# Keeping the low halves of the input-projection weights in DRAM across token blocks, with a third low-half buffer and a rebalanced work pool

A Trainium2 kernel in Tile, reviewed for correctness before it was run.

## The reference

~~~python
import jax, jax.numpy as jnp
from jax import lax
import numpy as np
D_MODEL = 1024
BATCH = 1
SEQ = 2048
DEPTH = 1
N_META = 16
CHUNK = 64
N_PAD = CHUNK - N_META
DN_HEADS = 4
DN_DK = 128
DN_DV = 128
CONV_K = 4
GLA_HEADS = 4
GLA_DK = 64
GLA_DV = 128
GLA_RANK = 16
GLA_NORMALIZER = 16.0
D_FF = 4 * D_MODEL
EPS = 1e-6
DN_QK = DN_HEADS * DN_DK
DN_V = DN_HEADS * DN_DV
GLA_QK = GLA_HEADS * GLA_DK
GLA_V = GLA_HEADS * GLA_DV
MIX_WIDTH = DN_V + GLA_V
SPLITS = (DN_QK, DN_QK, DN_V, DN_V, DN_HEADS, DN_HEADS, GLA_QK, GLA_QK, GLA_V, GLA_V, GLA_RANK)
IN_WIDTH = DN_QK * 2 + DN_V * 2 + DN_HEADS * 2 + GLA_QK * 2 + GLA_V * 2 + GLA_RANK
kernel_name = "hymba_gdn_gla_hybrid"
def rmsnorm(x, g):
    xf = x.astype(jnp.float32)
    y = xf * lax.rsqrt(jnp.mean(xf * xf, axis=-1, keepdims=True) + EPS)
    return (y * g.astype(jnp.float32)).astype(x.dtype)
def l2norm(x):
    xf = x.astype(jnp.float32)
    return xf * lax.rsqrt(jnp.sum(xf * xf, axis=-1, keepdims=True) + EPS)
def causal_conv(x, w):
    K = w.shape[0]
    T = x.shape[1]
    xp = jnp.pad(x, ((0, 0), (K - 1, 0), (0, 0)))
    y = xp[:, 0:T] * w[0]
    for i in range(1, K):
        y = y + xp[:, i:i + T] * w[i]
    return y
def to_head_chunks(x, n_heads):
    B, T, W = x.shape
    return x.reshape(B, T // CHUNK, CHUNK, n_heads, W // n_heads).transpose(0, 3, 1, 2, 4)
def scalar_chunks(x):
    B, T, H = x.shape
    return x.reshape(B, T // CHUNK, CHUNK, H).transpose(0, 3, 1, 2)
def from_head_chunks(o):
    B, H, N, C, d = o.shape
    return o.transpose(0, 2, 3, 1, 4).reshape(B, N * C, H, d)
def gated_delta_chunked(q, k, v, beta, g):
    B, H, N, C, dk = q.shape
    dv = v.shape[-1]
    q = q * (dk ** -0.5)
    gc = jnp.cumsum(g, axis=-1)
    tril = jnp.tril(jnp.ones((C, C), dtype=bool))
    strict = jnp.tril(jnp.ones((C, C), dtype=bool), -1)
    decay = jnp.exp(jnp.where(tril, gc[..., :, None] - gc[..., None, :], -jnp.inf))
    kb = k * beta[..., None]
    a = jnp.einsum('bhncd,bhnsd->bhncs', kb, k) * decay
    m = jnp.eye(C, dtype=jnp.float32) + jnp.where(strict, a, 0.0)
    rhs = jnp.concatenate([v * beta[..., None], kb * jnp.exp(gc)[..., None]], axis=-1)
    sol = lax.linalg.triangular_solve(m, rhs, left_side=True, lower=True, unit_diagonal=True)
    u = sol[..., :dv]
    w = sol[..., dv:]
    attn = jnp.einsum('bhncd,bhnsd->bhncs', q, k) * decay
    qg = q * jnp.exp(gc)[..., None]
    kd = k * jnp.exp(gc[..., -1:] - gc)[..., None]
    glast = jnp.exp(gc[..., -1])
    def step(S, xs):
        u_c, w_c, attn_c, qg_c, kd_c, gl_c = xs
        v_new = u_c - jnp.einsum('bhcd,bhde->bhce', w_c, S)
        o = jnp.einsum('bhcd,bhde->bhce', qg_c, S) + jnp.einsum('bhcs,bhse->bhce', attn_c, v_new)
        S = S * gl_c[..., None, None] + jnp.einsum('bhcd,bhce->bhde', kd_c, v_new)
        return S, o
    xs = (jnp.moveaxis(u, 2, 0), jnp.moveaxis(w, 2, 0), jnp.moveaxis(attn, 2, 0),
          jnp.moveaxis(qg, 2, 0), jnp.moveaxis(kd, 2, 0), jnp.moveaxis(glast, 2, 0))
    S0 = jnp.zeros((B, H, dk, dv), jnp.float32)
    _, o = lax.scan(step, S0, xs)
    return jnp.moveaxis(o, 0, 2)
def gla_chunked(q, k, v, g):
    B, H, N, C, dk = q.shape
    dv = v.shape[-1]
    q = q * (dk ** -0.5)
    b = jnp.cumsum(g, axis=-2)
    bref = b[..., C // 2:C // 2 + 1, :]
    qi = q * jnp.exp(b - bref)
    ki = k * jnp.exp(bref - b)
    tril = jnp.tril(jnp.ones((C, C), dtype=bool))
    A = jnp.where(tril, jnp.einsum('bhncd,bhnsd->bhncs', qi, ki), 0.0)
    o_intra = jnp.einsum('bhncs,bhnse->bhnce', A, v)
    qg = q * jnp.exp(b)
    kd = k * jnp.exp(b[..., -1:, :] - b)
    glast = jnp.exp(b[..., -1, :])
    def step(S, xs):
        qg_c, kd_c, v_c, gl_c = xs
        o = jnp.einsum('bhcd,bhde->bhce', qg_c, S)
        S = S * gl_c[..., None] + jnp.einsum('bhcd,bhce->bhde', kd_c, v_c)
        return S, o
    xs = (jnp.moveaxis(qg, 2, 0), jnp.moveaxis(kd, 2, 0), jnp.moveaxis(v, 2, 0), jnp.moveaxis(glast, 2, 0))
    S0 = jnp.zeros((B, H, dk, dv), jnp.float32)
    _, o_inter = lax.scan(step, S0, xs)
    return o_intra + jnp.moveaxis(o_inter, 0, 2)
def hybrid_layer(x, valid, norm1_g, w_in, conv_w, a_log, dt_bias, dn_norm_g,
                 gla_w2, gla_b, gla_norm_g, w_out, norm2_g, w_up, w_down):
    B, T, _ = x.shape
    vmask = valid[None, :, None]
    h = jnp.where(vmask, rmsnorm(x, norm1_g), 0).astype(x.dtype)
    proj = h @ w_in
    offs = [0]
    for s in SPLITS:
        offs.append(offs[-1] + s)
    (dq, dk_, dv, dz, db, da, gq, gk, gv, gr, glr) = [proj[..., offs[i]:offs[i + 1]] for i in range(len(SPLITS))]
    qkv = jax.nn.silu(causal_conv(jnp.concatenate([dq, dk_, dv], axis=-1), conv_w))
    q_dn = l2norm(to_head_chunks(qkv[..., :DN_QK], DN_HEADS))
    k_dn = l2norm(to_head_chunks(qkv[..., DN_QK:2 * DN_QK], DN_HEADS))
    v_dn = to_head_chunks(qkv[..., 2 * DN_QK:], DN_HEADS).astype(jnp.float32)
    beta = jax.nn.sigmoid(db.astype(jnp.float32))
    g_dn = -jnp.exp(a_log.astype(jnp.float32)) * jax.nn.softplus(da.astype(jnp.float32) + dt_bias.astype(jnp.float32))
    g_dn = jnp.where(vmask, g_dn, 0.0)
    o_dn = from_head_chunks(gated_delta_chunked(q_dn, k_dn, v_dn, scalar_chunks(beta), scalar_chunks(g_dn)))
    o_dn = rmsnorm(o_dn, dn_norm_g) * jax.nn.silu(dz.reshape(B, T, DN_HEADS, DN_DV).astype(jnp.float32))
    o_dn = o_dn.reshape(B, T, DN_V)
    g_gla = jax.nn.log_sigmoid((glr @ gla_w2 + gla_b).astype(jnp.float32)) / GLA_NORMALIZER
    g_gla = jnp.where(vmask, g_gla, 0.0)
    o_gla = gla_chunked(to_head_chunks(gq, GLA_HEADS).astype(jnp.float32),
                        to_head_chunks(gk, GLA_HEADS).astype(jnp.float32),
                        to_head_chunks(gv, GLA_HEADS).astype(jnp.float32),
                        to_head_chunks(g_gla, GLA_HEADS))
    o_gla = rmsnorm(from_head_chunks(o_gla), gla_norm_g) * jax.nn.silu(gr.reshape(B, T, GLA_HEADS, GLA_DV).astype(jnp.float32))
    o_gla = o_gla.reshape(B, T, GLA_V)
    mix = jnp.concatenate([o_dn, o_gla], axis=-1).astype(x.dtype)
    x = x + mix @ w_out
    h2 = rmsnorm(x, norm2_g)
    x = x + jnp.square(jax.nn.relu(h2 @ w_up)) @ w_down
    return x
def setup_inputs(seed: int = 0) -> dict:
    key = jax.random.key(seed)
    ks = jax.random.split(key, 20)
    f32 = jnp.float32
    x = jax.random.normal(ks[0], (BATCH, SEQ, D_MODEL), f32)
    meta_tokens = jax.random.normal(ks[1], (N_META, D_MODEL), f32)
    norm1_g = 1.0 + 0.02 * jax.random.normal(ks[2], (DEPTH, D_MODEL), f32)
    w_in = jax.random.normal(ks[3], (DEPTH, D_MODEL, IN_WIDTH), f32) * D_MODEL ** -0.5
    conv_w = jax.random.normal(ks[4], (DEPTH, CONV_K, 2 * DN_QK + DN_V), f32) * CONV_K ** -0.5
    a_log = jnp.log(jax.random.uniform(ks[5], (DEPTH, DN_HEADS), f32, 1.0, 16.0))
    dt = jnp.exp(jax.random.uniform(ks[6], (DEPTH, DN_HEADS), f32, math_log(0.001), math_log(0.1)))
    dt_bias = dt + jnp.log(-jnp.expm1(-dt))
    dn_norm_g = 1.0 + 0.02 * jax.random.normal(ks[7], (DEPTH, DN_DV), f32)
    gla_w2 = jax.random.normal(ks[8], (DEPTH, GLA_RANK, GLA_QK), f32) * GLA_RANK ** -0.5
    gla_b = 0.01 * jax.random.normal(ks[9], (DEPTH, GLA_QK), f32)
    gla_norm_g = 1.0 + 0.02 * jax.random.normal(ks[10], (DEPTH, GLA_DV), f32)
    w_out = jax.random.normal(ks[11], (DEPTH, MIX_WIDTH, D_MODEL), f32) * MIX_WIDTH ** -0.5
    norm2_g = 1.0 + 0.02 * jax.random.normal(ks[12], (DEPTH, D_MODEL), f32)
    w_up = jax.random.normal(ks[13], (DEPTH, D_MODEL, D_FF), f32) * D_MODEL ** -0.5
    w_down = jax.random.normal(ks[14], (DEPTH, D_FF, D_MODEL), f32) * D_FF ** -0.5
    final_norm_g = 1.0 + 0.02 * jax.random.normal(ks[15], (D_MODEL,), f32)
    return {"x": x, "meta_tokens": meta_tokens, "norm1_g": norm1_g, "w_in": w_in, "conv_w": conv_w,
            "a_log": a_log, "dt_bias": dt_bias, "dn_norm_g": dn_norm_g, "gla_w2": gla_w2, "gla_b": gla_b,
            "gla_norm_g": gla_norm_g, "w_out": w_out, "norm2_g": norm2_g, "w_up": w_up, "w_down": w_down,
            "final_norm_g": final_norm_g}
def math_log(v):
    return float(np.log(v))
def reference(x, meta_tokens, norm1_g, w_in, conv_w, a_log, dt_bias, dn_norm_g, gla_w2, gla_b,
              gla_norm_g, w_out, norm2_g, w_up, w_down, final_norm_g):
    B = x.shape[0]
    pad = jnp.zeros((B, N_PAD, D_MODEL), x.dtype)
    meta = jnp.broadcast_to(meta_tokens.astype(x.dtype)[None], (B, N_META, D_MODEL))
    h = jnp.concatenate([pad, meta, x], axis=1)
    T = h.shape[1]
    valid = jnp.arange(T) >= N_PAD
    for l in range(DEPTH):
        h = hybrid_layer(h, valid, norm1_g[l], w_in[l], conv_w[l], a_log[l], dt_bias[l], dn_norm_g[l],
                         gla_w2[l], gla_b[l], gla_norm_g[l], w_out[l], norm2_g[l], w_up[l], w_down[l])
    return rmsnorm(h, final_norm_g)[:, CHUNK:]
_drawn_inputs = setup_inputs
def setup_inputs(seed=0):
    import zlib
    import numpy as np
    out = dict(_drawn_inputs(seed))
    spreads = {}
    factors = {'dn_norm_g': 7.003,
     'gla_b': 8.0,
     'gla_norm_g': 6.291,
     'norm2_g': 3.431,
     'final_norm_g': 2.85}
    for name, (base, spread) in spreads.items():
        noise = np.random.default_rng([zlib.crc32(name.encode()), seed]).standard_normal(out[name].shape)
        drawn = base * np.exp(spread * noise) if base else spread * noise
        out[name] = __import__('jax').numpy.asarray(drawn.astype(out[name].dtype))
    for name, factor in factors.items():
        out[name] = (out[name] * factor).astype(out[name].dtype)
    return out
~~~

## The kernel before

This version passed the check below.

Parts that the change does not touch are left out, as marked.

~~~python
from contextlib import ExitStack
import numpy as np
import concourse.bass as bass
import concourse.tile as tile
from concourse import mybir
from concourse._compat import with_exitstack
F32 = mybir.dt.float32
F32R = mybir.dt.float32r
I32 = mybir.dt.int32
AF = mybir.ActivationFunctionType
ALU = mybir.AluOpType
PSUM = bass.MemoryType.PSUM
DRAM = bass.MemoryType.DRAM
D = 1024
SEQ = 2048
NMETA = 16
EPS = 1e-6
TB = 512
NB = SEQ // TB
C = 128
NCH = SEQ // C
NK = D // 128
NTOK = 390
NEG = -1.0e30
HP = 300
SH = 2.0**-24
# ... lines 27 to 34 left out
def hybrid_kernel(ctx: ExitStack, tc: tile.TileContext, I: dict, out: bass.AP):
    nc = tc.nc
    V, A, G, T = nc.vector, nc.scalar, nc.gpsimd, nc.tensor
    cp = ctx.enter_context(tc.tile_pool(name="const", bufs=1))
    dp = ctx.enter_context(tc.tile_pool(name="scratch", bufs=1, space=DRAM))
    mmp = ctx.enter_context(tc.tile_pool(name="mmp", bufs=4, space=PSUM))
    wp = ctx.enter_context(tc.tile_pool(name="wts", bufs=2))
    wstack = ctx.enter_context(ExitStack())
    wk = wstack.enter_context(tc.tile_pool(name="work", bufs=2))
    def const(name, shape, src=None, dt=F32):
        t = cp.tile(shape, dt, name=name)
        if src is not None:
            nc.sync.dma_start(out=t, in_=src)
        return t
    ident = const("ident", [128, 128])
    ones = const("ones", [128, 128])
    G.memset(ones, 1.0)
    def mm(name):
        return mmp.tile([128, 512], F32, name=name, tag="mm")
    def h4(t):
        return t.rearrange("p (h c) -> p h c", h=4)
    def t512(name):
        return wk.tile([128, 512], F32, name=name, tag="t512", bufs=4)
    def k4(name, q=wk):
        return q.tile([128, D], F32, name=name, tag="k4", bufs=4)
    def av(name, dt=F32, q=wk):
        return q.tile([128, TB + 4], dt, name=name, tag="av", bufs=8)
    def act(name, q=wk):
        hi = q.tile([128, TB], F32R, name=f"{name}h", tag="ah", bufs=8)
        lo = q.tile([128, TB], F32R, name=f"{name}l", tag="al", bufs=8)
        return hi, lo
    def rsqrt(pool, name, ss, p, n, scale, eps, r=None):
        u = pool.tile([128, n], F32, name=f"{name}_u", tag=f"rsu{n}")
        V.tensor_scalar(out=u[:p], in0=ss, scalar1=scale, scalar2=eps, op0=ALU.mult, op1=ALU.add)
        if r is None:
            r = pool.tile([128, n], F32, name=f"{name}_r", tag=f"rsr{n}")
        G.tensor_tensor(out=r[:p], in0=u[:p], in1=mhalf[:p, 0:n], op=ALU.pow)
        return r
    mhalf = const("mhalf", [128, 16])
    G.memset(mhalf, -0.5)
    def wchunk(src, n, q=wp, eng=V):
        raw = wp.tile([128, 2, 512], F32, name="wraw", tag="wr", bufs=3)
        nc.sync.dma_start(out=raw[:, :, 0:n], in_=src)
        hi = q.tile([128, 2, 512], F32R, name="whi", tag="wh")
        lo = q.tile([128, 2, 512], F32R, name="wlo", tag="wl")
        with tc.high_priority(offset=HP):
            A.copy(out=hi[:, :, 0:n], in_=raw[:, :, 0:n])
            eng.tensor_tensor(
                out=lo[:, :, 0:n], in0=raw[:, :, 0:n], in1=hi[:, :, 0:n].bitcast(F32), op=ALU.subtract
            )
        return raw, hi, lo
    def split(src, hi, lo, scale=None):
        if scale is None:
            A.copy(out=hi, in_=src)
            V.tensor_tensor(out=lo, in0=src, in1=hi.bitcast(F32), op=ALU.subtract)
        else:
            A.activation(out=hi, in_=src, func=AF.Copy, scale=scale)
            V.scalar_tensor_tensor(out=lo, in0=src, scalar=scale, in1=hi.bitcast(F32), op0=ALU.mult, op1=ALU.subtract)
    def mm3(o, a, b, first, last):
        (ah, al), (bh, bl) = a, b
        T.matmul(o, lhsT=ah, rhs=bh, start=first, stop=False)
        T.matmul(o, lhsT=ah, rhs=bl, start=False, stop=False)
        T.matmul(o, lhsT=al, rhs=bh, start=False, stop=last)
    qkv_d = [dp.tile([128, 12, TB], F32, name=f"qkv_d{b}") for b in range(NB)]
    gv_d = [dp.tile([4, 128, 512], F32, name=f"gv_d{b}") for b in range(NB)]
    gate_d = [dp.tile([4, 128, 1024], F32, name=f"gate_d{b}") for b in range(NB)]
    gla_d = [dp.tile([128, 6, TB], F32, name=f"gla_d{b}") for b in range(NB)]
    gcr_d = [dp.tile([16, 128], F32, name=f"gcr_d{b}") for b in range(NB)]
    gcm_d = dp.tile([4, NMETA], F32, name="gcm_d")
    mix_d = [dp.tile([128, 8, TB], F32, name=f"mix_d{b}") for b in range(NB)]
    xs_d = [dp.tile([128, NK, TB], F32, name=f"xs_d{i}") for i in range(2)]
    sq_d = [dp.tile([128, 16, TB], F32, name=f"sq_d{i}") for i in range(7)]
    scan = ctx.enter_context(ExitStack())
    bps = scan.enter_context(tc.tile_pool(name="bps", bufs=4, space=PSUM))
    bp = scan.enter_context(tc.tile_pool(name="scan", bufs=1))
    def ps(name):
        return bps.tile([128, 512], F32, name=name, tag="ps")
    tri = bp.tile([128, 128], F32, name="tri")
    madd = bp.tile([128, 128], F32, name="madd")
    mint = bp.tile([128, 128], I32, name="mint")
    beta = [bp.tile([128, 4, 4], F32, name=f"beta{b}") for b in range(NB)]
    gct = [bp.tile([128, 4, 4], F32, name=f"gct{b}") for b in range(NB)]
    beta_m = bp.tile([NMETA, 1, 4], F32, name="beta_m")
    gct_m = bp.tile([NMETA, 1, 4], F32, name="gct_m")
    S = bp.tile([128, 4, 128], F32, name="S")
    Sg = bp.tile([128, 4, 128], F32, name="Sg")
    G.memset(Sg, 0.0)
    kqv_m = bp.tile([128, 12, NMETA], F32, name="kqv_m")
    gla_m = bp.tile([128, 4, NMETA], F32, name="gla_m")
    gv_m = bp.tile([NMETA, 512], F32, name="gv_m")
    def phase_a(b, kc, late=None):
        convw, tails, g1, ealog, dtb, w2, gb, rmask = kc
        meta = b == 0
        def log1p(e, p, shape, tag):
            q = t512("l1p") if shape == [512] else wk.tile([128] + shape, F32, name="l1p", tag=tag)
            V.tensor_scalar(out=q[:p], in0=e, scalar1=LOG1P[-1], scalar2=None, op0=ALU.mult)
            for ck in LOG1P[-2::-1]:
                yield False
                V.scalar_tensor_tensor(out=q[:p], in0=q[:p], scalar=ck, in1=e, op0=ALU.add, op1=ALU.mult)
            return q
        hT = {}
        def normless(k):
            if k not in hT:
                xk = t512("xk")
                nc.sync.dma_start(out=xk, in_=I["xT"][b, k])
# ... lines 140 to 142 left out
        rt = wk.tile([128, 4], F32, name="rt", tag="rt")
        rb = wk.tile([128, 512], F32, name="rb", tag="rb", bufs=1)
        if meta:
            hm = wk.tile([128, NK, 32], F32, name="hm", tag="hm", bufs=1)
# ... lines 147 to 151 left out
            eq = wk.tile([128, 2, NMETA], F32, name="eq", tag="eq", bufs=1)
        def stats():
            if late is not None:
                late(0)
            ss = wk.tile([128, 4], F32, name="ss", tag="ss")
            for t in range(4):
                xt = k4("xt")
                r0 = b * TB + t * 128
                nc.sync.dma_start(out=xt, in_=I["x"][r0 : r0 + 128, :])
                A.activation(out=xt, in_=xt, func=AF.Square, accum_out=ss[:, t : t + 1])
            rsqrt(wk, "n1", ss, 128, 4, 1.0 / D, EPS, rt)
            pb = mm("rstd_bc")
            for t in range(4):
                dg = wk.tile([128, 128], F32, name="dg", tag="dg")
                G.tensor_scalar(out=dg, in0=ident, scalar1=rt[:, t : t + 1], scalar2=None, op0=ALU.mult)
                T.matmul(pb[:, t * 128 : (t + 1) * 128], lhsT=ones, rhs=dg, start=True, stop=True)
            A.copy(out=rb, in_=pb)
            if meta:
                xm = k4("xm")
                G.memset(xm, 0.0)
                for q in range(4):
                    nc.sync.dma_start(out=xm[32 * q : 32 * q + NMETA, :], in_=I["meta"])
                ssm = wk.tile([128, 1], F32, name="ssm", tag="ssm", bufs=1)
                A.activation(out=xm, in_=xm, func=AF.Square, accum_out=ssm)
                rm = rsqrt(wk, "n1m", ssm, 128, 1, 1.0 / D, EPS)
                for half in range(2):
                    c0 = 64 * half
                    V.tensor_tensor(
                        out=eq[:, half, :], in0=ident[:, c0 : c0 + NMETA], in1=ident[:, c0 + 32 : c0 + 32 + NMETA], op=ALU.add
                    )
                V.tensor_scalar(out=eq, in0=eq, scalar1=rm, scalar2=None, op0=ALU.mult)
        stages = []
        def step(between):
            for job in list(stages):
                if between or not job[1]:
                    job[1] = next(job[0], None)
                    if job[1] is None:
                        stages.remove(job)
        def group(src, n, chan, evac, on_done, meta_n=0, on_meta=None, mid=None):
            banks = [mm("pa") for _ in range(4)]
            pm = ps("pmeta") if meta_n else None
            mh = meta_n // 2
            for kk in range(4):
                raw, wh, wl = wchunk(src[kk], n, eng=G if kk in (1, 2) else V)
                for j in range(4):
                    for k2 in range(2):
                        k = 2 * kk + k2
                        js = slice(j * 128, (j + 1) * 128)
                        h = normless(k)
                        w = (wh[:, k2, 0:n], wl[:, k2, 0:n])
                        if chan:
                            mm3(banks[j], [x[:, js] for x in w], h, k == 0, k == NK - 1)
                        else:
                            mm3(banks[j][:, 0:n], [x[:, js] for x in h], w, k == 0, k == NK - 1)
                step(False)
                for q in range(4 if meta_n else 0):
                    half, k2 = divmod(q, 2)
                    T.matmul(
                        pm[32 * q : 32 * q + 32, 0:mh],
                        lhsT=hm[:, 2 * kk + k2, :],
                        rhs=raw[:, k2, half * mh : (half + 1) * mh],
                        start=kk == 0,
                        stop=kk == 3,
                    )
            if mid is not None:
                mid()
            if meta_n:
                sb = k4("msb")
                V.tensor_copy(out=sb[:, 0:mh], in_=pm[:, 0:mh])
                po = ps("pmeta2")
# ... lines 222 to 235 left out
        def scalars(sm, p, nt, bt, gc, gcr):
            w = [128, nt, 4]
            def tl(name):
                return wk.tile(w, F32, name=name, tag="sm4", bufs=8)
# ... lines 240 to 258 left out
            row = wk.tile([16, 128], F32, name="gcrow", tag="gcrow", bufs=1)
            V.tensor_copy(out=row[0:n, 0:p], in_=pr[0:n, 0:p])
            nc.sync.dma_start(out=gcr, in_=row[0:n, 0:p])
        def gla_decay(sm, p, nt, dst, done=None):
# ... lines 263 to 265 left out
            for t in range(nt):
                T.transpose(pt[0:16, t * 128 : t * 128 + p], sm[:p, t, 8:24], ident[:p, :p])
            glrT = k4("glrT")[0:16]
            A.copy(out=glrT[:, 0:n], in_=pt[0:16, 0:n])
            for j in range(2):
# ... lines 271 to 278 left out
                l = yield from log1p(e[:, 0:n], 128, [512] if n == 512 else [n], f"l1p_{n}")
                V.scalar_tensor_tensor(out=x[:, 0:n], in0=x[:, 0:n], scalar=0.0, in1=l[:, 0:n], op0=ALU.min, op1=ALU.subtract)
                V.tensor_tensor_scan(out=dst[j], data0=rmask[:, 0:n], data1=x[:, 0:n], initial=0.0, op0=ALU.mult, op1=ALU.add)
            if done is not None:
                done()
        sm = wk.tile([128, 4, 24], F32, name="sm", tag="sm")
# ... lines 285 to 296 left out
        def decays():
            bb = k4("bb").rearrange("p (j c) -> p j c", j=2)
            jobs = [
                scalars(sm, 128, 4, beta[b], gct[b], gcr_d[b]),
                gla_decay(sm, 128, 4, [bb[:, 0, :], bb[:, 1, :]], lambda: nc.sync.dma_start(out=gla_d[b][:, 4:6, :], in_=bb)),
            ]
            if meta:
                jobs.append(scalars(smm, NMETA, 1, beta_m, gct_m, gcm_d))
                jobs.append(gla_decay(smm, NMETA, 1, [gla_m[:, 2, :], gla_m[:, 3, :]]))
# ... lines 306 to 322 left out
        def conv_group(i):
            def meta_c(pm):
# ... lines 325 to 328 left out
                y = wk.tile([128, 4, NMETA], F32, name="ym", tag="ym")
                z = wk.tile([128, 4, NMETA], F32, name="zm", tag="zm")
# ... lines 331 to 344 left out
            def evac_c(j, pt):
                raw = av("craw")
                V.tensor_tensor(out=raw[:, 3 : TB + 3], in0=pt, in1=rb, op=ALU.mult)
                return raw
            def done_c(j, raw):
                m = 4 * i + j
                V.tensor_copy(out=raw[:, 0:3], in_=tails[:, m, :])
                V.tensor_copy(out=tails[:, m, :], in_=raw[:, TB : TB + 3])
                y = t512("cy")
                A.activation(out=y, in_=raw[:, 0:TB], func=AF.Copy, scale=convw[:, m, 0:1])
                for q in range(1, 4):
                    V.scalar_tensor_tensor(
                        out=y, in0=raw[:, q : q + TB], scalar=convw[:, m, q : q + 1], in1=y, op0=ALU.mult, op1=ALU.add
                    )
                th = t512("cth")
                A.activation(out=th, in_=y, func=AF.Tanh, scale=0.5)
                V.scalar_tensor_tensor(out=y, in0=th, scalar=1.0, in1=y, op0=ALU.add, op1=ALU.mult)
                nc.sync.dma_start(out=qkv_d[b][:, m, :], in_=y)
            group(I["wch"][i], 512, True, evac_c, done_c, 512 if meta else 0, meta_c)
        if meta:
            smm = wk.tile([128, 1, 24], F32, name="smm", tag="smm", bufs=1)
            raw_m = wk.tile([128, 12, NMETA + 3], F32, name="raw_m", tag="raw_m", bufs=1)
            G.memset(raw_m, 0.0)
        group(I["wtk"][0], NTOK, False, evac_tok, done_t0, NTOK if meta else 0, meta_t0, stats)
        if late is not None:
            late(1)
        decays()
        for i in range(3):
            conv_group(i)
        if late is not None:
            late(2)
        group(I["wch"][3], 512, True, evac_g, done_g, 512 if meta else 0, meta_g)
        group(I["wtk"][1], NTOK, False, evac_tok, done_t1, 146 if meta else 0, meta_t1)
        group(I["wtk"][2], NTOK, False, evac_tok, lambda t, st: gate_piece(st[:, 0:NTOK], t, 244, NTOK))
        group(I["wtk"][3], NTOK, False, evac_tok, lambda t, st: gate_piece(st[:, 0:NTOK], t, 634, NTOK))
        assert not stages
    def b2k(name, tag, bufs, dt=F32):
        return bp.tile([128, 4, 128], dt, name=name, tag=tag, bufs=bufs)
    ATs = [bp.tile([128, 4, 128], F32, name=f"AT{i}") for i in range(1)]
    V4s = [bp.tile([128, 4, 128], F32, name=f"V4{i}") for i in range(2)]
# ... lines 385 to 388 left out
    def dn_pre(c):
        p = C if c is not None else NMETA
        r = {}
        gcb = b2k("gcb", "gcb", 2)
        if c is not None:
            b, t = divmod(c, 4)
            kqv = bp.tile([128, 12, 128], F32, name="kqv", tag="kqv", bufs=2)
# ... lines 396 to 405 left out
        ss = bp.tile([128, 8], F32, name="ss8", tag="ss8", bufs=2)
# ... lines 407 to 409 left out
        n8 = 4
        if c is not None:
            n8 = 8
            pq = ps("pq")
# ... lines 414 to 419 left out
        nkh = bp.tile([128, 4], F32, name="nkh", tag="nkh", bufs=2)
        V.tensor_scalar(out=nkh[:p], in0=ss[:p, 0:4], scalar1=0.5, scalar2=2 * EPS, op0=ALU.mult, op1=ALU.add)
        V.tensor_tensor(out=nkh[:p], in0=nkh[:p], in1=rk[:p, 0:4], op=ALU.mult)
        brk2 = bp.tile([128, 4], F32, name="brk2", tag="brk2", bufs=3)
        V.tensor_tensor(out=brk2[:p], in0=rk[:p, 0:4], in1=rk[:p, 0:4], op=ALU.mult)
        V.tensor_tensor(out=brk2[:p], in0=brk2[:p], in1=bt[:p], op=ALU.mult)
        nbrk2 = bp.tile([128, 4], F32, name="nbrk2", tag="nbrk2", bufs=2)
        V.tensor_scalar(out=nbrk2[:p], in0=brk2[:p], scalar1=-1.0, scalar2=None, op0=ALU.mult)
        if c is not None:
            rq = bp.tile([128, 4], F32, name="rq", tag="rq", bufs=3)
            V.tensor_scalar(out=rq, in0=rk[:, 4:8], scalar1=float(128**-0.5), scalar2=None, op0=ALU.mult)
            r["rq"] = rq
        ngc = bp.tile([128, 4], F32, name="ngc", tag="ngc", bufs=2)
        V.tensor_scalar(out=ngc[:p], in0=gc[:p], scalar1=-1.0, scalar2=None, op0=ALU.mult)
        egd = bp.tile([128, 4], F32, name="egd", tag="egd", bufs=2)
# ... lines 435 to 452 left out
        U = b2k("U", "U", 2)
        for h in range(4):
            V.scalar_tensor_tensor(
                out=U[:p, h, 0:p], in0=h4(pkk)[:p, h, 0:p], scalar=nbrk2[:p, h : h + 1], in1=gm[:p, h, 0:p], op0=ALU.mult, op1=ALU.mult
            )
        if c is not None:
            pqk = ps("pqk")
            for h in range(4):
# ... lines 461 to 466 left out
    def dn_inverse(rs, vts):
        meta = rs[0]["c"] is None
        nq = 1 if meta else 4
        w = NMETA if meta else 32
        L = 4 * nq * len(rs)
        name = "m" if meta else str(rs[0]["c"])
        d1 = dp.tile([L, w, w], F32, name=f"inv_u{name}")
        d2 = dp.tile([L, w, w], F32, name=f"inv_v{name}")
# ... lines 475 to 479 left out
        v = bp.tile([32, 1024], F32, name="inv_v", tag="inv_v", bufs=1)
        tm = bp.tile([32, 256], F32, name="inv_t", tag="inv_t", bufs=1)
# ... lines 482 to 539 left out
    def post(po, scale, gate, mix):
        sq = b2k("sq", "tmp", 6)
        ms = bp.tile([128, 4], F32, name="ms", tag="ms", bufs=2)
        for h in range(4):
            A.activation(out=sq[:, h, :], in_=h4(po)[:, h, :], func=AF.Square, accum_out=ms[:, h : h + 1])
        if scale is not None:
            V.tensor_tensor(out=ms, in0=ms, in1=scale, op=ALU.mult)
            V.tensor_tensor(out=ms, in0=ms, in1=scale, op=ALU.mult)
        f = rsqrt(bp, "f", ms, 128, 4, 1.0 / 128, EPS)
        if scale is not None:
            V.tensor_tensor(out=f, in0=f, in1=scale, op=ALU.mult)
        for h in range(4):
# ... lines 552 to 554 left out
    def dn_rec(r, gate, mix, first):
# ... lines 556 to 558 left out
        A.activation(out=egc[:, :, 0:p], in_=gcb[:, :, 0:p], func=AF.Exp)
        if c is not None:
            kg = b2k("kg", "tmp", 6)
            qg = b2k("qg", "tmp", 6)
# ... lines 563 to 565 left out
            for h in range(4):
                T.matmul(h4(pk)[:, h, :], lhsT=kg[:, h, :], rhs=S[:, h, :], start=True, stop=True)
            V.tensor_tensor(out=rr, in0=rr, in1=h4(pk), op=ALU.subtract)
        py = ps("py")
        for h in range(4):
            T.matmul(h4(py)[:p, h, :], lhsT=vt[:p, h, 0:p], rhs=rr[:p, h, :], start=True, stop=True)
        vs = b2k("vs", "tmp", 6)
        V.tensor_tensor(out=vs[:p], in0=h4(py)[:p], in1=bc4(brk2[:p], 128, p), op=ALU.mult)
        if c is not None:
            po = ps("po")
            for h in range(4):
                T.matmul(h4(po)[:, h, :], lhsT=qg[:, h, :], rhs=S[:, h, :], start=True, stop=False)
                T.matmul(h4(po)[:, h, :], lhsT=r["at"][:, h, :], rhs=vs[:, h, :], start=False, stop=True)
        pu = ps("pu")
        for h in range(4):
# ... lines 581 to 583 left out
        else:
            for h in range(4):
                V.scalar_tensor_tensor(
                    out=S[:, h, :], in0=S[:, h, :], scalar=egc[:, h, p - 1 : p], in1=h4(pu)[:, h, :], op0=ALU.mult, op1=ALU.add
                )
        if c is not None:
            post(po, r["rq"], gate, mix)
    NRM = 1.0 / 16.0
    def gla_meta():
        n = NMETA
        kd = bp.tile([128, 2, 192], F32, name="kd", tag="kd", bufs=1)
        bv = gla_m[:, 2:4, :]
        V.tensor_tensor(out=kd[:, :, 0:n], in0=bv[:, :, n - 1 : n].broadcast_to([128, 2, n]), in1=bv, op=ALU.subtract)
        A.activation(out=kd[:, :, 0:n], in_=kd[:, :, 0:n], func=AF.Exp, scale=NRM)
        V.tensor_tensor(out=kd[:, :, 0:n], in0=kd[:, :, 0:n], in1=gla_m[:, 0:2, :], op=ALU.mult)
# ... lines 599 to 601 left out
        kdt = bp.tile([128, 2, 128], F32, name="gkdt", tag="gkdt", bufs=1)
# ... lines 603 to 616 left out
    def gla(c, gate, mix):
        b, t = divmod(c, 4)
        gl = bp.tile([128, 6, 128], F32, name="gl", tag="gl", bufs=1)
        nc.sync.dma_start(out=gl, in_=gla_d[b][:, :, t * 128 : (t + 1) * 128])
        gv = bp.tile([128, 512], F32, name="gv", tag="gv", bufs=1)
# ... lines 622 to 624 left out
        def t1k(name):
            return bp.tile([128, 2, 128], F32, name=name, tag="g1k", bufs=4)
        bv = gl[:, 4:6, :]
        b4 = c64(bv)
        dq = t1k("dq")
        V.tensor_tensor(out=c64(dq), in0=b4, in1=b4[:, :, :, 32:33].broadcast_to([128, 2, 2, 64]), op=ALU.subtract)
        qi = bp.tile([128, 2, 128], F32, name="qi", tag="qi", bufs=1)
        ki = bp.tile([128, 2, 128], F32, name="ki", tag="ki", bufs=1)
# ... lines 633 to 638 left out
        dl = t1k("dl")
        V.tensor_tensor(out=c64(dl), in0=b4[:, :, :, 63:64].broadcast_to([128, 2, 2, 64]), in1=b4, op=ALU.subtract)
        A.activation(out=dl, in_=dl, func=AF.Exp, scale=NRM)
        qg = bp.tile([128, 2, 192], F32, name="gqg", tag="gqg", bufs=1)
        kd = bp.tile([128, 2, 192], F32, name="kd", tag="kd", bufs=1)
# ... lines 644 to 646 left out
        ga = bp.tile([128, 2], F32, name="gall", tag="gall", bufs=2)
# ... lines 648 to 674 left out
        kdt = bp.tile([128, 2, 128], F32, name="gkdt", tag="gkdt", bufs=1)
        A.copy(out=kdt, in_=pt[:, 0:256].rearrange("p (a b) -> p a b", a=2))
        po = ps("pog")
        for h in range(4):
            j, rr = h // 2, slice(64 * (h % 2), 64 * (h % 2) + 64)
            T.matmul(h4(po)[:, h, :], lhsT=at[:, 2 * (h % 2) + h // 2, :], rhs=gv[:, h * 128 : (h + 1) * 128], start=True, stop=False)
            T.matmul(h4(po)[:, h, :], lhsT=qg[:, j, 0:128], rhs=Sg[:, h, :], start=False, stop=True)
        pu = ps("pgu")
        for h in range(4):
# ... lines 684 to 722 left out
    def scan_pair(c0):
# ... lines 724 to 727 left out
        for r in rs:
            c = r["c"]
            b, t = divmod(c, 4)
            for i in (1, 0):
# ... lines 732 to 734 left out
                if i == 0:
                    if c == c0:
                        dn_levels(rs)
                    dn_rec(r, gate, mix, False)
                else:
                    gla(c, gate, mix)
                flush_mix()
                late_mix.append((c, i, mix))
        if c0 + 2 == NCH:
            flush_mix()
    def square_sum(tot, x, first, tmp, eng=G):
        if first:
            A.activation(out=tot, in_=x, func=AF.Square)
            return
        sq = tmp("sqk")[:, 0 : x.shape[-1]]
        A.activation(out=sq, in_=x, func=AF.Square)
        eng.tensor_tensor(out=tot, in0=tot, in1=sq, op=ALU.add)
    def products(chunks, mov, bank, chunk=None):
        banks = [bank("pc") for _ in range(4)]
        last = len(chunks) - 1
        for c, src in enumerate(chunks):
            if chunk is None:
                _, wh, wl = wchunk(src, 512)
                ws = [(wh[:, k2], wl[:, k2]) for k2 in range(2)]
            else:
                ws = chunk(src)
            order = [(j, k2) for j in range(4) for k2 in range(2)] if chunk is None else [(j, k2) for k2 in range(2) for j in range(4)]
            for j, k2 in order:
                w = [x[:, j * 128 : (j + 1) * 128] for x in ws[k2]]
                mm3(banks[j], w, mov[2 * c + k2], c == 0 and k2 == 0, c == last and k2 == 1)
        return banks
    small1 = [
        lambda name: wk.tile([128, 128], F32, name=name, tag="dg"),
        lambda name: wk.tile([128, 4], F32, name=name, tag={"n3_u": "rsu4", "n3_r": "rsr4"}[name]),
    ]
    def phase_c(b, kc, spill=None):
        g2, fg, gain = kc
        xp = [k4("acc").rearrange("p (k t) -> p k t", k=2) for _ in range(4)]
        for j, t in enumerate(xp):
            nc.sync.dma_start(out=t, in_=I["xT"][b, 2 * j : 2 * j + 2].rearrange("k p t -> p k t"))
# ... lines 775 to 783 left out
        tot = cp.tile([128, 512], F32, name="tot", tag="tot", bufs=1)
        for half in range(2):
            banks = products([I["wo"][half, kk] for kk in range(4)], mx, mm)
            for j in range(4):
                k = 4 * half + j
# ... lines 789 to 794 left out
        v = cp.tile([128, 512], F32, name="vb", tag="vb", bufs=1)
# ... lines 796 to 802 left out
        def finish(small=small1, ys=None):
# ... lines 804 to 816 left out
            for k in range(NK):
                x = acc[k]
                if spill is not None:
                    x = ys("y1")
                    nc.sync.dma_start(out=x, in_=spill[:, k, :])
                V.scalar_tensor_tensor(out=x, in0=x, scalar=fg[:, k : k + 1], in1=v, op0=ALU.mult, op1=ALU.mult)
                if spill is not None:
                    nc.sync.dma_start(out=out[128 * k : 128 * (k + 1), b * TB : (b + 1) * TB], in_=x)
                elif k % 2:
                    o = out[128 * (k - 1) : 128 * (k + 1), b * TB : (b + 1) * TB].rearrange("(k p) t -> p k t", k=2)
                    nc.sync.dma_start(out=o, in_=xp[k // 2])
        for g in range(8):
            banks = products([I["wup"][g, kk] for kk in range(4)], h2, mm)
            sq = []
            for j in range(4):
# ... lines 832 to 839 left out
            for half in range(2):
                banks = products([I["wdn"][g, half, kk] for kk in range(2)], sq, mm)
                for j in range(4):
                    x = acc[4 * half + j]
                    V.tensor_tensor(out=x, in0=x, in1=banks[j], op=ALU.add)
                    if g == 7:
                        square_sum(tot, x, False, t512)
                        if spill is not None:
                            nc.sync.dma_start(out=spill[:, 4 * half + j, :], in_=x)
        after.append(finish)
    def wo_block(b, kc, mx, x, tot, bank, f512, chunk, dgt, rsp):
# ... lines 851 to 856 left out
        for half in range(2):
            banks = products([I["wo"][half, kk] for kk in range(4)], mx, bank, chunk)
            for j in range(4):
                k = 4 * half + j
# ... lines 861 to 866 left out
    def token_scale(terms, bank, dgt, rsp, eps, n=512):
# ... lines 868 to 871 left out
        for x in terms:
            for t in range(nt):
                o = pf[0][:, t : t + 1] if len(terms) == 1 else pf[t][:, 0:1]
                T.matmul(o, lhsT=x[:, t * 128 : (t + 1) * 128], rhs=ones[:, 0:1], start=x is terms[0], stop=x is terms[-1])
        f = rsp("n3_r")
        w = nt // len(pf)
# ... lines 878 to 891 left out
    def last_pair(kc, wk_close):
        g2, fg, gain = kc
        mm2p = ctx.enter_context(tc.tile_pool(name="mm2", bufs=4, space=PSUM))
        turn = [0]
        def bank2(name):
            return mm2p.tile([128, 512], F32, name=name, tag="mm")
# ... lines 898 to 901 left out
        opa = opa_s.enter_context(tc.tile_pool(name="opa", bufs=1, side="right", reuse_waits="tile"))
        def operand(pool, name):
            return [
                tuple(pool.tile([128, TB], F32R, name=f"{name}{x}", tag=f"o{x}", bufs=8) for x in "hl") for _ in range(4)
            ]
        raw = raw_s.enter_context(tc.tile_pool(name="raw", bufs=1, side="right", reuse_waits="tile"))
        def r512(name, tag, bufs, dt=F32):
            return raw.tile([128, TB], dt, name=name, tag=tag, bufs=bufs)
        def chunk1(src):
            o = []
            for k2 in range(2):
                w = w3p.tile([128, 512], F32, name="w3", tag="w3", bufs=2)
                nc.sync.dma_start(out=w, in_=src[:, k2, :])
                hi, lo = [w3p.tile([128, 512], F32R, name=f"w3{x}", tag=f"w3{x}", bufs=3) for x in "hl"]
                with tc.high_priority(offset=HP):
                    A.copy(out=hi, in_=w)
                    V.tensor_tensor(out=lo, in0=w, in1=hi.bitcast(F32), op=ALU.subtract)
                o.append((hi, lo))
            return o
        w3_s = ctx.enter_context(ExitStack())
        w3p = w3_s.enter_context(tc.tile_pool(name="w3", bufs=1, side="right", reuse_waits="tile"))
# ... lines 923 to 925 left out
        small3 = [
            lambda name: raw.tile([128, 128], F32, name=name, tag="t1", bufs=4),
            lambda name: raw.tile([128, 4], F32, name=name, tag=name, bufs=1),
# ... lines 929 to 936 left out
        y1_d = dp.tile([128, NK, TB], F32, name="y1_d")
        phase_c(1, kc, y1_d)
        ops = {}
        def make(name, pool, src):
            ops[name] = operand(pool, name)
            for (hi, lo), x in zip(ops[name], src):
                split(x, hi, lo)
        b11, b21, b12, b22 = x2[0:4], x2[4:8], x3[0:4], x3[4:8]
        t1 = [r512("t1", "t1", 4) for _ in range(4)]
        make("B11", opa, b11)
        make("B21", opa, b21)
        def comb(o, a, b, op=ALU.subtract):
            for x, y, z in zip(o, a, b):
                V.tensor_tensor(out=x, in0=y, in1=z, op=op)
# ... lines 951 to 956 left out
        opb = opb_s.enter_context(tc.tile_pool(name="opb", bufs=1, reuse_waits="tile"))
        s7t = [opb.tile([128, 2, 512], F32, name="s7", tag="s7", bufs=2)]
        def part(name, x):
            return [opb.tile([128, TB], F32R, name=f"{name}{x}", tag=f"{name}{x}", bufs=4) for _ in range(4)]
        parts = {n: part(n[:-1], n[-1]) for n in ("B22h", "T2h", "T2l", "T1h", "T1l", "T3h", "T3l", "T4h", "T4l", "B22l")}
        for name, src in (("T2", b11), ("T1", t1), ("T3", b12), ("B22", b22), ("T4", b21)):
            ops[name] = list(zip(parts[name + "h"], parts[name + "l"]))
            for (hi, lo), x in zip(ops[name], src):
                split(x, hi, lo)
        raw_s.close()
        ev = ctx.enter_context(tc.tile_pool(name="ev", bufs=1, side="right", reuse_waits="tile"))
        def e512(name, tag, bufs, dt=F32):
            return ev.tile([128, TB], dt, name=name, tag=tag, bufs=bufs)
        def wpair(hi, lo, x):
            with tc.high_priority(offset=HP):
                A.copy(out=hi, in_=x)
                V.tensor_tensor(out=lo, in0=x, in1=hi.bitcast(F32), op=ALU.subtract)
        def wtile():
            return [wp.tile([128, 2, 512], F32R, name=f"w7{x}", tag=f"w{x}") for x in "hl"]
        for g in range(16):
            ra, rc = [wp.tile([128, 2, 512], F32, name="w7", tag="wr", bufs=3) for _ in range(2)]
            nc.sync.dma_start(out=ra, in_=I["up7"][g][:, 0:2, :])
            nc.sync.dma_start(out=rc, in_=I["up7"][g][:, 2:4, :])
            s12 = s7t.pop() if s7t else opb.tile([128, 2, 512], F32, name="s7", tag="s7", bufs=2)
            s34 = opb.tile([128, 2, 512], F32, name="s7", tag="s7", bufs=2)
# ... lines 982 to 985 left out
            with tc.high_priority(offset=HP):
                V.tensor_tensor(out=s12[:, 0], in0=rc[:, 0], in1=rc[:, 1], op=ALU.add)
                V.tensor_tensor(out=s12[:, 1], in0=s12[:, 0], in1=ra[:, 0], op=ALU.subtract)
            hi, lo = wtile()
            wpair(hi, lo, s12)
            w["S1"], w["S2"] = [(hi[:, i], lo[:, i]) for i in range(2)]
            with tc.high_priority(offset=HP):
                V.tensor_tensor(out=s34[:, 0], in0=ra[:, 0], in1=rc[:, 0], op=ALU.subtract)
                V.tensor_tensor(out=s34[:, 1], in0=ra[:, 1], in1=s12[:, 1], op=ALU.subtract)
            hi, lo = wtile()
            wpair(hi, lo, s34)
# ... lines 997 to 1035 left out
            c1, c3, c2 = kept("c1"), kept("c3"), kept("c2")
            V.tensor_tensor(out=c1, in0=q12, in1=q11, op=ALU.subtract)
            V.tensor_tensor(out=c3, in0=q22, in1=q12, op=ALU.subtract)
            V.tensor_tensor(out=c2, in0=c3, in1=q11, op=ALU.add)
            V.tensor_tensor(out=q21, in0=q21, in1=c2, op=ALU.subtract)
            for i, x in ((3, c1), (4, c3), (5, c2), (6, q21)):
                nc.sync.dma_start(out=sq_d[i][:, g, :], in_=x)
            if g == 0:
                small = [
                    lambda name: ev.tile([128, 128], F32, name=name, tag="dge", bufs=2),
                    lambda name: ev.tile([128, 4], F32, name=name, tag=name, bufs=1),
# ... lines 1047 to 1049 left out
        dn = ctx.enter_context(tc.tile_pool(name="dn", bufs=1, reuse_waits="tile"))
        E, S4 = [], {}
        def split_s4(g):
            hi = dn.tile([128, 512], F32R, name="s4h", tag="s4h", bufs=16)
            A.copy(out=hi, in_=E[g])
            if g in (1, 9):
                lo = dn.tile([128, 512], F32R, name="s4l", tag="s4l", bufs=2)
            else:
                lo = opa.tile([128, 512], F32R, name="s4l", tag="oh" if g < 8 else "ol", bufs=8)
            V.tensor_tensor(out=lo, in0=E[g], in1=hi.bitcast(F32), op=ALU.subtract)
            S4[g] = (hi, lo)
        def d512(name, bufs=1):
            return dn.tile([128, 512], F32, name=name, tag=name, bufs=bufs)
        tots = [d512("tot7", 2) for _ in range(2)]
        sq0, fb0 = [[d512(x, 2) for _ in range(2)] for x in ("sq7", "fb7")]
        s10 = [dn.tile([128, 512], F32, name='s1', tag='s1', bufs=2) for _ in range(2)]
        br0 = [dn.tile([128, 2, 512], F32, name="br", tag="br", bufs=4) for _ in range(4)]
        y = {}
        def moving(srcs, g, cols=slice(0, TB)):
            m = len(srcs)
            n = cols.stop - cols.start
            br = br0.pop(0) if br0 else dn.tile([128, 2, 512], F32, name="br", tag="br", bufs=4)
            for i, q in enumerate(srcs):
                nc.sync.dma_start(out=br[:, i, 0:n], in_=sq_d[q][:, g, cols])
            hi, lo = [dn.tile([128, 2, 512], F32R, name=f"b{x}", tag=f"b{x}", bufs=2) for x in "hl"]
# ... lines 1075 to 1083 left out
        def wraw(g, sel):
            r = wp.tile([128, 2, 512], F32, name="w7", tag="wr", bufs=3)
# ... lines 1086 to 1098 left out
        for g in range(16):
# ... lines 1100 to 1104 left out
            E.append(opa.tile([128, 512], F32, name="ek", tag="oh" if g < 8 else "ol", bufs=8))
# ... lines 1106 to 1113 left out
        for g in range(16):
            r = wraw(g, slice(2, 4))
            t = s10.pop(0) if s10 else dn.tile([128, 512], F32, name="s1", tag="s1", bufs=2)
# ... lines 1117 to 1121 left out
            step(bk, halves(hi, lo), moving((3, 6), g), g)
            V.tensor_tensor(out=E[g], in0=E[g], in1=t, op=ALU.subtract)
            if g % 2:
                split_s4(g)
# ... lines 1126 to 1132 left out
        for g in range(16):
            a11 = dn.tile([128, 512], F32, name="a11", tag="a11", bufs=3)
            nc.sync.dma_start(out=a11, in_=I["dn7"][g][:, 0, :])
            r = wraw(g, slice(2, 4))
            t = dn.tile([128, 2, 512], F32, name="s3", tag="s3", bufs=1)
            with tc.high_priority(offset=HP):
                V.tensor_tensor(out=t[:, 1], in0=a11, in1=r[:, 0], op=ALU.subtract)
                V.tensor_tensor(out=t[:, 0], in0=r[:, 1], in1=t[:, 1], op=ALU.subtract)
            hi, lo = wtile()
# ... lines 1142 to 1156 left out
        small7 = [
            lambda name: dn.tile([128, 128], F32, name=name, tag="dg7", bufs=2),
            lambda name: dn.tile([128, 4], F32, name=name, tag=name, bufs=2),
# ... lines 1160 to 1206 left out
    def small(name, shape, src=None):
        t = wk.tile(shape, F32, name=name, bufs=1)
# ... lines 1209 to 1292 left out
def build(arrays):
    import concourse.bacc as bacc
    nc = bacc.Bacc("TRN2", target_bir_lowering=False, num_devices=1)
    ins = {
        k: nc.dram_tensor(f"in_{k}_dram", v.shape, mybir.dt.from_np(v.dtype), kind="ExternalInput").ap()
        for k, v in arrays.items()
    }
    out = nc.dram_tensor("out_0_dram", (D, SEQ), F32, kind="ExternalOutput").ap()
# ... lines 1301 to 1310 left out
~~~

## The change

Phase A splits each fp32 weight chunk of the input projections into a high and a low float32r part, and it repeats that subtraction for every one of the four token blocks. The change computes the low part only for block 0, saves it to the DRAM tiles `lo_d`, and loads it by DMA for blocks 1 to 3, which takes work off VectorE and GpSimd. Every third chunk puts its low part in an extra `wl3` buffer so that weight preparation can run further ahead. One `k4` buffer is given up to pay for the new one.

~~~diff
--- before.py
+++ after.py
@@ -55,9 +55,9 @@
         return t.rearrange("p (h c) -> p h c", h=4)
     def t512(name):
         return wk.tile([128, 512], F32, name=name, tag="t512", bufs=4)
     def k4(name, q=wk):
-        return q.tile([128, D], F32, name=name, tag="k4", bufs=4)
+        return q.tile([128, D], F32, name=name, tag="k4", bufs=3)
     def av(name, dt=F32, q=wk):
         return q.tile([128, TB + 4], dt, name=name, tag="av", bufs=8)
     def act(name, q=wk):
         hi = q.tile([128, TB], F32R, name=f"{name}h", tag="ah", bufs=8)
@@ -71,18 +71,26 @@
         G.tensor_tensor(out=r[:p], in0=u[:p], in1=mhalf[:p, 0:n], op=ALU.pow)
         return r
     mhalf = const("mhalf", [128, 16])
     G.memset(mhalf, -0.5)
-    def wchunk(src, n, q=wp, eng=V):
+    def wchunk(src, n, q=wp, eng=V, save=None, saved=None, third=False):
         raw = wp.tile([128, 2, 512], F32, name="wraw", tag="wr", bufs=3)
         nc.sync.dma_start(out=raw[:, :, 0:n], in_=src)
         hi = q.tile([128, 2, 512], F32R, name="whi", tag="wh")
-        lo = q.tile([128, 2, 512], F32R, name="wlo", tag="wl")
+        if third:
+            lo = wk.tile([128, 2, 512], F32R, name="wlo", tag="wl3", bufs=1)
+        else:
+            lo = q.tile([128, 2, 512], F32R, name="wlo", tag="wl")
+        if saved is not None:
+            nc.sync.dma_start(out=lo[:, :, 0:n].bitcast(F32), in_=saved[:, :, 0:n])
         with tc.high_priority(offset=HP):
             A.copy(out=hi[:, :, 0:n], in_=raw[:, :, 0:n])
-            eng.tensor_tensor(
-                out=lo[:, :, 0:n], in0=raw[:, :, 0:n], in1=hi[:, :, 0:n].bitcast(F32), op=ALU.subtract
-            )
+            if saved is None:
+                eng.tensor_tensor(
+                    out=lo[:, :, 0:n], in0=raw[:, :, 0:n], in1=hi[:, :, 0:n].bitcast(F32), op=ALU.subtract
+                )
+        if save is not None:
+            nc.sync.dma_start(out=save[:, :, 0:n], in_=lo[:, :, 0:n].bitcast(F32))
         return raw, hi, lo
     def split(src, hi, lo, scale=None):
         if scale is None:
             A.copy(out=hi, in_=src)
@@ -103,8 +111,9 @@
     gcm_d = dp.tile([4, NMETA], F32, name="gcm_d")
     mix_d = [dp.tile([128, 8, TB], F32, name=f"mix_d{b}") for b in range(NB)]
     xs_d = [dp.tile([128, NK, TB], F32, name=f"xs_d{i}") for i in range(2)]
     sq_d = [dp.tile([128, 16, TB], F32, name=f"sq_d{i}") for i in range(7)]
+    lo_d = [[dp.tile([128, 2, 512], F32, name=f"lo_d{i}{k}") for k in range(4)] for i in range(8)]
     scan = ctx.enter_context(ExitStack())
     bps = scan.enter_context(tc.tile_pool(name="bps", bufs=4, space=PSUM))
     bp = scan.enter_context(tc.tile_pool(name="scan", bufs=1))
     def ps(name):
@@ -186,14 +195,18 @@
                 if between or not job[1]:
                     job[1] = next(job[0], None)
                     if job[1] is None:
                         stages.remove(job)
+        count = [0]
         def group(src, n, chan, evac, on_done, meta_n=0, on_meta=None, mid=None):
             banks = [mm("pa") for _ in range(4)]
             pm = ps("pmeta") if meta_n else None
             mh = meta_n // 2
+            gi = count[0]
+            count[0] += 1
             for kk in range(4):
-                raw, wh, wl = wchunk(src[kk], n, eng=G if kk in (1, 2) else V)
+                d = lo_d[gi][kk]
+                raw, wh, wl = wchunk(src[kk], n, eng=G if kk in (1, 2) else V, **{"save" if meta else "saved": d}, third=(4 * gi + kk) % 3 == 2)
                 for j in range(4):
                     for k2 in range(2):
                         k = 2 * kk + k2
                         js = slice(j * 128, (j + 1) * 128)
~~~

## The check

The check is the build for the chip, then a run in the instruction-level simulator with its race detector on. The run must end, and the outputs must be finite and agree with the reference within bounds. The ways it can end:

A. it passes
B. a data race: two accesses to the same memory (SBUF, PSUM or DRAM) that nothing orders, a PSUM bank conflict among them
C. a semaphore race: a wait that different increments can meet, or an increment or clear that is not ordered with a wait and can change what the wait sees
D. deadlock or hang: instructions wait on each other for ever, whether the build finds the cycle, the simulator stops, or the run times out
E. NaN or inf turns up in an output or on the way
F. wrong values: finite, but they differ from the reference by more than the check allows
G. a read of memory that was never written or still holds another tile's data, or an access out of bounds
H. the build refuses the kernel: no space, an operand or instruction that the hardware rules do not allow, or a check of the builder such as low-precision accumulation
I. the chip stops the program with an error

## The review, before the run

**Least trusted place: `k4` going from `bufs=4` to `bufs=3`.** The tag is shared by everything that calls `k4`, in both phases, so every caller has to be counted.

Phase C holds its residual accumulator in this tag: `xp = [k4("acc").rearrange(...) for _ in range(4)]`. Each tile is 128 x 1024 fp32 and holds two of the `NK = 8` blocks, so four tiles are needed at once. The lines in `finish` that scale `x = acc[k]` and then store `xp[k // 2]` show that `acc[k]` is a view into `xp`.

- First writes: the four loads `nc.sync.dma_start(out=t, in_=I["xT"][b, 2 * j : 2 * j + 2]...)`. With three slots, the loads for j = 0, 1, 2 take all of them, and j = 3 needs one released.
- Last uses: each tile is accessed again by `V.tensor_tensor(out=x, in0=x, in1=banks[j], op=ALU.add)` in every g from 0 to 7. After that it is read by `square_sum` at g == 7, and then by the spill store or by `finish`.
- Cycle: those adds need `banks` from `products(I["wdn"]...)` over `sq`. `sq` comes from `products(I["wup"]...)` over `h2`, and the `wup` contraction runs over all eight blocks. The code that builds `h2` is elided, but blocks 6 and 7 of the residual live in `xp[3]`. So `xp[0]` to `xp[2]` cannot be released until `xp[3]` has been loaded, and `xp[3]` cannot be loaded until one of them is released.

Reordering cannot help, because the dependency runs through data. Both `phase_c(b, kc)` and `phase_c(1, kc, y1_d)` use this path with the default `q=wk`. The old count was exactly four, with no slack. The slot scheduler should find this at build time.

**Other `k4` users.** In phase A, `xt`, `xm`, `msb`, `glrT` and `bb` share the tag. In block 0 the two `glrT` tiles, `bb` and an `msb` can overlap, which is tight at three. `msb` is short-lived, so this looks like waiting rather than a cycle, though elided lines prevent full proof.

**Group and chunk counts.** Phase A calls `group` for wtk0, three conv groups, wch3, wtk1, wtk2 and wtk3. That is 8 groups of 4 chunks, matching `lo_d` 8 x 4. `count` is created per `phase_a` call, so `gi` restarts at 0 for each block. The `src` and `n` of each group do not depend on the block, so the saved data and columns match.

**DRAM order and initialisation.** Block 0 writes `save[:, :, 0:n]`, and later blocks read the same range. These are pool tiles, like `qkv_d`, so the dependency is tracked. No unwritten column is read.

**`wl3`.** It is used when `(4 * gi + kk) % 3 == 2`, one chunk in three, with one slot. The previous holder is released by its own chunk's matmuls and, in block 0, its save DMA, which wait on nothing later. `products` leaves `third=False`, so it does not touch `wl3`.

**Space.** One `k4` slot is 4 KiB per partition and `wl3` is 4 KiB, both in `wk`, so the net is zero. `lo_d` adds 16 MiB of DRAM.

**Dtype.** Both DMAs see `lo` as F32 through `bitcast`, so neither casts. The Trainium skill's "DMA: Bandwidth & Descriptors" page says that a float32r destination counts as a cast and that casts are limited to GpSimd-issued DMAs; the bitcast avoids that. A builder rule on who may produce a float32r matmul operand is a small remaining risk, and it would probably come after slot scheduling.

**Numerics.** The saved bits are the same `raw - hi` that was computed before, so blocks 1 to 3 see the same low parts.

**Races.** No manual semaphores are added, and no PSUM use changes.

Chances: A 3%, B 1%, C 0.5%, D 91%, E 0.5%, F 0.5%, G 0.5%, H 2.5%, I 0.5%.

Forecast: D

## The result

The version deadlocked.

~~~text
DeadlockException: Deadlock detected!
Tile acc_10134 (needed by I-10138, InstDMACopy from kernel.py::787) is waiting for a slot of tag 'k4' of pool 'work' (bufs=3); all of that tag's slots are held by acc_10131, acc_10132, acc_10133.
Tile whi_10565 (needed by I-10567, InstTensorCopy from kernel.py::86) is waiting for a slot of tag 'wh' of pool 'wts' (bufs=2); all of that tag's slots are held by whi_10505, whi_10535.
Tile wraw_10697 (needed by I-10698, InstDMACopy from kernel.py::77) is waiting for a slot of tag 'wr' of pool 'wts' (bufs=3); all of that tag's slots are held by wraw_10563, wraw_10593, wraw_10667.
Tile pc_10501 (needed by I-10521, InstMatmult from kernel.py::103) is waiting for a slot of tag 'mm' of pool 'mmp' (bufs=4); all of that tag's slots are held by pc_10344, pc_10345, pc_10499, pc_10500.
If the tiles on a line above must be live at the same time, raise bufs= for their tag or give some of them another tag.
  line 1320, in kernel: nc = build(arrays)
  line 1314, in build: with tile.TileContext(nc, schedule_with_timeline_sim=True) as tc:
~~~

## The repair

A later version passed the same check. Against the failing version:

~~~diff
--- before.py
+++ after.py
@@ -50,19 +50,19 @@
     ones = const("ones", [128, 128])
     G.memset(ones, 1.0)
     def mm(name):
         return mmp.tile([128, 512], F32, name=name, tag="mm")
     def h4(t):
         return t.rearrange("p (h c) -> p h c", h=4)
     def t512(name):
         return wk.tile([128, 512], F32, name=name, tag="t512", bufs=4)
     def k4(name, q=wk):
-        return q.tile([128, D], F32, name=name, tag="k4", bufs=3)
+        return q.tile([128, D], F32, name=name, tag="k4", bufs=4)
     def av(name, dt=F32, q=wk):
         return q.tile([128, TB + 4], dt, name=name, tag="av", bufs=8)
     def act(name, q=wk):
         hi = q.tile([128, TB], F32R, name=f"{name}h", tag="ah", bufs=8)
         lo = q.tile([128, TB], F32R, name=f"{name}l", tag="al", bufs=8)
         return hi, lo
     def rsqrt(pool, name, ss, p, n, scale, eps, r=None):
         u = pool.tile([128, n], F32, name=f"{name}_u", tag=f"rsu{n}")
         V.tensor_scalar(out=u[:p], in0=ss, scalar1=scale, scalar2=eps, op0=ALU.mult, op1=ALU.add)
@@ -71,19 +71,19 @@
         G.tensor_tensor(out=r[:p], in0=u[:p], in1=mhalf[:p, 0:n], op=ALU.pow)
         return r
     mhalf = const("mhalf", [128, 16])
     G.memset(mhalf, -0.5)
     def wchunk(src, n, q=wp, eng=V, save=None, saved=None, third=False):
         raw = wp.tile([128, 2, 512], F32, name="wraw", tag="wr", bufs=3)
         nc.sync.dma_start(out=raw[:, :, 0:n], in_=src)
         hi = q.tile([128, 2, 512], F32R, name="whi", tag="wh")
         if third:
-            lo = wk.tile([128, 2, 512], F32R, name="wlo", tag="wl3", bufs=1)
+            lo = wp.tile([128, 2, 512], F32R, name="wlo", tag="wr", bufs=3)
         else:
             lo = q.tile([128, 2, 512], F32R, name="wlo", tag="wl")
         if saved is not None:
             nc.sync.dma_start(out=lo[:, :, 0:n].bitcast(F32), in_=saved[:, :, 0:n])
         with tc.high_priority(offset=HP):
             A.copy(out=hi[:, :, 0:n], in_=raw[:, :, 0:n])
             if saved is None:
                 eng.tensor_tensor(
                     out=lo[:, :, 0:n], in0=raw[:, :, 0:n], in1=hi[:, :, 0:n].bitcast(F32), op=ALU.subtract
~~~

## Which parts matter

Each of these was run through the same check:

- only the part of the repair at lines 59 to 59 (from `return q.tile([128, D], F32, name=name, tag="k4", bufs=3)`) of the failing version: was refused by the build ("ValueError: Not enough space for pool "scan" with 87.8125 kb per partition, max_allocated=0 in MemoryType.SB. There was 86.375 kb per partition left /   Pool allocated at kernel.py:118 /   line 1320, in kernel: nc = build(arrays)")
- only the part of the repair at lines 80 to 80 (from `lo = wk.tile([128, 2, 512], F32R, name="wlo", tag="wl3", bufs=1)`) of the failing version: deadlocked, as before

## Why

**The fault.** The line is `return q.tile([128, D], F32, name=name, tag="k4", bufs=3)`. Phase C takes its residual from that tag in one go: `xp = [k4("acc").rearrange("p (k t) -> p k t", k=2) for _ in range(4)]`. Each tile holds two of the `NK = 8` blocks, so all four must be live together. Three slots cannot hold them.

**Code order.** The four `acc` tiles are numbered 10131 to 10134, and the four loads that first write them follow as 10135 to 10138. I-10138 is therefore the load for j = 3. The holders acc_10131 to acc_10133 come first in the code and the waiter acc_10134 comes last.

**Why the holders never let go.** Their tiles are still added to by `V.tensor_tensor(out=x, in0=x, in1=banks[j], op=ALU.add)` in every trip up to g = 7. Those adds come after all the products before them. Those products cannot finish while the fourth tile, blocks 6 and 7, is unwritten. So the load of the fourth tile waits for a release that itself waits for that load.

**The other three lines of the message are the queue behind it.**
- One weight chunk takes 30 numbers: three tiles, a load, a copy, a subtraction and 24 matmuls. The group with banks pc_10499 to pc_10502 has its first matmul at 10509. Each bank gets six per chunk, so I-10521 is the first matmul of bank j = 2 in the group's first chunk. It needs pc_10501.
- The earlier pc_10344 and pc_10345 still hold two of the four `mm` banks. If their group began at pc_10342, they are j = 2 and 3 of the second `wo` half, which are blocks 6 and 7 in the missing tile. That fits, but the evacuation lines are left out.
- whi_10505 and whi_10535 are the group's first two chunks. They stay held by matmuls that have no bank, so the third chunk's whi_10565 waits.
- wraw_10563 cannot be released without that copy. It stays in the `wr` ring with wraw_10593 and wraw_10667, ahead of wraw_10697.

**The repair.** Restoring `bufs=4` removes the cycle. Alone it was refused for space: "scan" needed 87.8125 kb and 86.375 kb was left, 1.4375 kb short. The `wl3` tile costs 2 x 512 x 4 bytes, 4 KiB per partition. The second part puts that low half into tag `wr` of `wp`, whose slots already have that size, so `work` gets the 4 KiB back. That part alone deadlocked as before.

So the first part is the cure and the second pays for it. Both are needed for this kernel to build. It is a true cure: four live tiles now have four slots.

The `lo_d` tiles, the `save` and `saved` transfers, the `count` index and the choice of every third chunk are untouched by the repair. They are not part of the fault.

**Not settled.** The message does not show which call of `phase_c` stopped. Dropping `wl3` altogether with four `k4` slots is not run.

## On a chip

Nothing reached the chip, because the deadlock was found while the kernel was being built. The Trainium skill's "Debugging Trainium Hangs" page lists an unsatisfiable set of dependencies or waits as a cause of kernel hangs, so a program with this cycle in its waits would be expected to hang there; that is not run.

## The review in hindsight

The review was right, and the deciding step was counting the callers of `k4`: "four tiles are needed at once", against three slots, with the note that the old count was "exactly four, with no slack". It also saw that the adds through g = 7 keep the first three tiles from being released.

It closed the cycle through `h2` and the `wup` contraction over all eight blocks, and it said that the code that builds `h2` is left out. The tool names a stop that the review did not list: the later product group halted in its first chunk for want of a PSUM bank, because two earlier `pc` banks had not been evacuated. The review did not carry the shortage into `mm`, which has four slots while each call of `products` takes four. The conclusion does not change.

Its space line was consistent with the later run: the trade of one `k4` slot for `wl3` was what made the kernel fit, and undoing only half of it was refused.

## What to carry to other kernels

Before lowering `bufs` on a shared tag, list every caller in the whole kernel and find the largest number of its tiles that must be live at once; a caller far from the edited code may need all of them. A list comprehension that takes N tiles of one tag and uses them all until the end of a loop needs at least N slots when, as here, the later uses of the other tiles depend on data from the last one. In a deadlock message with several lines, look first for one whose holders and waiter all belong to one set of tiles, since the other full rings may only be queued behind it. When a slot was given up to pay for another buffer, restoring it can also mean finding its space elsewhere, as the refused half of this repair shows.
